# A change to a kernel

A Trainium2 kernel in raw Bass. Each change is traced through the code before it is run; then its result is given, and at the end why.

## The inputs

From the reference program:

~~~python
D_MODEL = 1024
BATCH = 1
SEQ = 512
DEPTH = 2
N_A = max(1, DEPTH // 2)
N_B = DEPTH - N_A
HGRN_HEADS = 8
HGRN_DK = D_MODEL // HGRN_HEADS
HGRN_DV = D_MODEL // HGRN_HEADS
HGRN_FDIM = HGRN_HEADS * HGRN_DK
HGRN_CHUNK = 16
SB_HEADS = 8
SB_HEAD_DIM = 128
SB_DIM = SB_HEADS * SB_HEAD_DIM
SB_QBLOCK = 128
PEER_HEADS = 4
PEER_NKEYS = 128
PEER_N = PEER_NKEYS * PEER_NKEYS
PEER_DK = 256
PEER_TOPK = 16
PEER_TOKEN_BLOCK = 128
NORM_EPS = 1e-6
DEPTH_2 = 1
H_A = 4
DK_A = 128
DV_A = 128
W_A = H_A * DV_A
CONV_W = 4
CHUNK = 64
H_B = 4
R_KV = 128
DV_B = 128
W_B = H_B * DV_B
H_IDX = 8
D_IDX = 64
TOPK_MAX = 256
Q_BLOCK = 128
N_BUCKETS = 32
MAX_EXACT = 16
MAX_DIST = 128
EPS = 1e-6
SPLITS = (3 * W_A, W_A, H_A, H_A, H_B * R_KV, R_KV, W_B, H_IDX * D_IDX, D_IDX, H_IDX)
SPLIT_OFFSETS = (3072 // 2, 2048, 2052, 2056, 2568, 2696, 3208, 3720, 3784)
D_IN = 3792
_drawn_inputs = setup_inputs
def setup_inputs(seed=0):
    out = dict(first_inputs(seed))
    for name, value in second_inputs(seed + 1).items():
        if name != "x":
            out[name + "_2"] = value
    return out
def setup_inputs(seed=0):
    import zlib
    import numpy as np
    out = dict(_drawn_inputs(seed))
    spreads = {}
    factors = {'norm_mix_g': 5.547,
     'norm_ffn_g': 11.333,
     'hgrn_lb_logits': 3.596,
     'hgrn_onorm_g': 7.281,
     'kv_ada_b': 5.399,
     'kv_norm_g': 7.911,
     'final_norm_g': 2.695,
     'b_ada_2': 4.402,
     'g_gdn_2': 27.914,
     'g_kv_2': 8.0,
     'rel_bias_2': 2.828,
     'g_post_2': 10.834}
    for name, (base, spread) in spreads.items():
        noise = np.random.default_rng([zlib.crc32(name.encode()), seed]).standard_normal(out[name].shape)
        drawn = base * np.exp(spread * noise) if base else spread * noise
        out[name] = __import__('jax').numpy.asarray(drawn.astype(out[name].dtype))
    for name, factor in factors.items():
        out[name] = (out[name] * factor).astype(out[name].dtype)
    return out
~~~

## The kernel

This version passes the check below. Parts that the changes do not touch are left out, as marked.

~~~python
from contextlib import ExitStack
import concourse.bass as bass
from concourse import mybir
P = 128
T = 512
NT = T // P
D = 1024
ND = D // P
H = 8
CH = 16
NCH = P // CH
EPS = 1e-6
PH = 4
TOPK = 16
NKEYS = 128
NEXP = NKEYS * NKEYS
SLOTS = PH * TOPK
HA = 4
HB = 4
# ... lines 20 to 26 left out
WCOLS = 512
NRING = 3
VCOLS = 512
VK = 2
NVRING = 5
NPART = 2
# ... lines 33 to 38 stand in the diff
F32 = mybir.dt.float32
I32 = mybir.dt.int32
# ... lines 41 to 51 left out
MOD0, MOD1, MODK, MOD2, NMOD = 0, 48, 96, 112, 136
C_ID, C_ONE, C_GE, C_LE = 0, 1, 2, 3
NCONST = 4
class Chain:
    def __init__(self, eng, sem):
        self.eng, self.sem, self.n = eng, sem, 0
    def __call__(self, ins, but=0):
        self.n += 1
        ins.then_inc(self.sem, 1)
        if self.n > but:
            self.eng.wait_ge(self.sem, self.n - but)
def slab_plan():
# ... lines 64 to 75 stand in the diff
def vector_plan():
    wide = [("ada_w", 0, 6), ("ada_w", 1, 6), ("kv_ada_w", None, 2), ("w_ada_2", 0, 3)]
    return [(name, layer, c, k) for name, layer, n in wide for c in range(0, n * D, VCOLS) for k in range(0, ND, VK)]
# ... lines 79 to 81 left out
def build(nc, io, out, ctx):
    uses = {}
    def sbuf(stack, name, shape, dt=F32):
        uses[name] = uses.get(name, 0) + 1
        if uses[name] > 1:
            name = f"{name}_{uses[name]}"
        return stack.enter_context(nc.sbuf_tensor(name, shape, dt))
    spent = []
    def sems(stack, *names):
        some = [nc.alloc_semaphore(name=n) for n in names]
        stack.callback(spent.extend, some)
        return some
# ... lines 94 to 97 left out
    ps = ctx.enter_context(nc.psum_tensor("ps", [P, 8, 512], F32))
# ... lines 99 to 101 left out
    mod = sbuf(ctx, "mod", [P, NMOD])
    lb = sbuf(ctx, "lb", [P, 2, H])
    h = sbuf(ctx, "h", [P, NT, D])
    xT = sbuf(ctx, "xT", [P, ND, T])
    rows = sbuf(ctx, "rows", [P, 4, D])
    ring = sbuf(ctx, "ring", [P, NRING, ND, WCOLS])
    ident, ones = const[:, C_ID, :], const[:, C_ONE, :]
    suffix, prefix = const[:, C_GE, :], const[:, C_LE, :]
    below, upto, causal = imask[:, 0, :], imask[:, 1, :], imask[:, 2, :]
    def v(name, i=0, n=None):
        a, m = VEC[name]
        return vec[:, a + i:a + i + (m if n is None else n)]
    plan = slab_plan()
    kept_of, first_of = [], {}
# ... lines 116 to 128 stand in the diff
        return ring[:, i % NRING]
# ... lines 130 to 136 stand in the diff
    v_loaded = sems(ctx, *[f"v_loaded{i}" for i in range(NVRING)])
    def load_vslab(eng, i):
        if i < len(vslabs):
            eng.dma_start(vring[:, i % NVRING].rearrange("p k n -> p (k n)"), io["vslabs"][i]).then_inc(v_loaded[i % NVRING], 16)
    def project(name, slab_jobs, vectors=(), after=None, beside=None, banks=range(6)):
        jobs = [(i, job) for i, js in slab_jobs for job in js]
# ... lines 143 to 155 left out
                def _(sp):
                    for i, _ in slab_jobs:
                        n = last_job[i]
                        sp.wait_ge(filled, n + 1)
                        sp.wait_ge(taken[jobs[n][1][1]], order[jobs[n][1][1]].index(n) + 1)
                        load_slab(sp, i + NRING)
                    if nv and not jobs:
                        sp.wait_ge(part_sum, VK * (nv - 4))
                        for i in range(NRING):
                            load_slab(sp, i)
                @block.gpsimd
                def _(pool):
                    for m in range(nv):
                        pool.wait_ge(part_sum, VK * (m + 1))
                        load_vslab(pool, v0 + m + NVRING)
# ... lines 171 to 200 left out
                def _(act):
                    step = Chain(act, act_step)
                    for n, (i, (mms, eng, evac)) in enumerate(jobs):
                        if eng == "act":
                            act.wait_ge(filled, n + 1)
                            evac(nc.scalar, ps[:, banks[n % NBANK], :], step).then_inc(act_out, 1)
                        if beside:
                            beside["act"](act, n)
# ... lines 209 to 262 left out
    def func_out(dst, func, scale=1.0):
# ... lines 264 to 266 left out
    def norm_to_xT(name, mods, work=None):
# ... lines 268 to 309 left out
                def _(pe):
                    for k in range(ND):
                        for t in range(NT):
                            if k == 0:
                                pe.wait_ge(scaled, t + 1)
                            mm = nc.tensor.transpose(ps[:, k, P * t:P * t + P], xn[:, t, P * k:P * k + P], ident)
                        mm.then_inc(turned, 1)
    def root(act, n, x, root_in, root_mid, root_out):
        act.wait_ge(root_in, n + 1)
        nc.scalar.activation(x, x, ACT.Ln).then_inc(root_mid, 1)
        act.wait_ge(root_mid, n + 1)
        nc.scalar.activation(x, x, ACT.Exp, scale=-0.5).then_inc(root_out, 1)
    LOG, CUM, EXPS, PREP, REACH = range(5)
    TURN, OUT, SUM, ROOT, GATE = range(REACH + NCH + 1, REACH + NCH + 6)
# ... lines 324 to 329 left out
    def hgrn_half(st, p, tl, q_all, f_all, v_all, g_all):
# ... lines 331 to 340 left out
        ss = sbuf(st, f"hg{p}_ss", [P, H])
# ... lines 342 to 418 left out
        def dve_side(dve):
# ... lines 420 to 430 left out
            for s in range(HSTEPS):
                for u, k in hgrn_at.get(s, []):
# ... lines 433 to 493 left out
                    elif k == SUM:
                        dve.wait_ge(o_out, 2 * u + 2)
                        step(ve.tensor_reduce(ss[:], f_of[t], AX.X, ALU.add))
                        ve.tensor_scalar(ss[:], ss[:], 1.0 / P, EPS, ALU.mult, ALU.add).then_inc(root_in, 1)
                    elif k == GATE:
                        dve.wait_ge(root_out, u + 1)
                        step(ve.tensor_tensor(q_of[t], q_of[t], ss[:].unsqueeze(2).broadcast_to([P, H, P]), ALU.mult))
                        if t < NT - 1:
                            dve.wait_ge(st_done, u + 1)
# ... lines 503 to 509 stand in the diff
            if not made:
                made.append(side(eng))
            if n >= lag:
                next(made[0], None)
            if n == 31:
                for _ in made[0]:
                    pass
# ... lines 517 to 613 stand in the diff
        asks = [(0, -4, -2)] if p else [(0, -7, -5), (1, -4, -2)]
        stages = {"product": 0, "take": 2, "soft": 2, "top": 4, "sums": 4, "total": 7, "expo": 8, "output": 9, "return": 11}
        at = {"mean": 2, "root": 2, "scale": 3}
        jobs, s = [], 4
# ... lines 618 to 633 left out
        steps = s + 2 * H + 3
# ... lines 635 to 652 left out
        plan = side_plan(p)
# ... lines 654 to 670 left out
    def mix_side(st, p, z, sp_, mask, qr, other_read, finished, bank_free):
        k_all, vs_all = ring[:, 1], ring[:, 2].rearrange("p k n -> p (k n)").rearrange("p (t d) -> p t d", t=NT)
        c0 = 2 * P * p
        own = slice(c0, c0 + 2 * P)
        q_in = xT[:, :, 2 * P - c0:4 * P - c0]
        wide = lambda x: x.rearrange("p (a b) -> p a b", b=2 * P)
        xn = lambda t: q_in[:, 4 * t:4 * t + 4, :]
        width = [2 * P if n <= 2 * p else P for n in range(2 * p + 2)]
        total = sum(width)
# ... lines 680 to 686 stand in the diff
         added, ask_out, made, z_out, small, logs, sp_ready, cs_done, z_sum, weights, o_done, o_out, dve_s) = sems(
# ... lines 688 to 960 left out
    def second_side(st, p, half, whole, frow, frow_loaded, other_read=None, finished=None):
        c0 = 2 * P * p
        own = slice(c0, c0 + 2 * P)
# ... lines 964 to 970 stand in the diff
        (squared, root_in, root_mid, root_out, normed, scaled, turned, turn_act, turn_dve, job_done, act_out, dve_out, dve_s) = sems(
# ... lines 972 to 974 left out
        gain, scale, shift = v("pre_g"), mod[:, MOD2 + 8:MOD2 + 16], mod[:, MOD2:MOD2 + 8]
# ... lines 976 to 1045 left out
        def dve_side(dve):
            step = Chain(dve, dve_s)
            ve = nc.vector
            for s in range(SECOND_STEPS):
# ... lines 1050 to 1068 left out
                for n in second_evac_at.get(s, []):
# ... lines 1070 to 1077 left out
                    elif kind in ON_DVE:
# ... lines 1079 to 1087 left out
                        else:
# ... lines 1089 to 1097 left out
                            ins = ve.scalar_tensor_tensor(half["qkv"][:, i, :], raw[:, 3:3 + 2 * P], cw[:, 3, i:i + 1], tap[:, 0, :],
                                                          ALU.mult, ALU.add)
# ... lines 1100 to 1110 stand in the diff
            hot = sbuf(st, "hot", [P, SLOTS, TOPK])
            cand = hot[:].rearrange("p (h k) i -> p h (k i)", h=PH)
# ... lines 1113 to 1129 left out
            landed = sems(st, *[f"landed{i}" for i in range(GRING)])
            (keys_loaded, made, made_out, scored, taken, routed, dotted, gelu_done, diag_ready, used_pe, sum_out, best_ready,
             exps, shared, dve_s, iota_ready, moved, eye_ready, gated, finished, frow_loaded) = sems(st, *["peer_" + x for x in (
                "keys", "made", "made_out", "scored", "taken", "routed", "dotted", "gelu", "diag", "used_pe", "sum_out", "best",
                "exps", "shared", "dve", "iota", "moved", "eye", "gated", "finished", "frow")])
            table = io["peer_uv"].rearrange("l n d -> (l n) d")
# ... lines 1136 to 1141 stand in the diff
            for w in range(NW):
                if w < NT:
# ... lines 1144 to 1146 left out
            def made_by(w):
                return number["back", w, 1] + 1
            make_at, take_at, score_at = {}, {}, {}
            for w in range(1, NW):
# ... lines 1151 to 1155 left out
                elif w in COLD:
                    at = SLOTS * (w - 1) + SIDE_END
                for m in range(2):
# ... lines 1159 to 1165 stand in the diff
                if half:
# ... lines 1167 to 1179 stand in the diff
                    while done[p] < until:
                        next(programs[p])
# ... lines 1182 to 1270 left out
            with nc.Block() as block:
# ... lines 1272 to 1290 stand in the diff
                            pe.wait_ge(sides[(w - NT) // 2]["ask_out"], H)
# ... lines 1292 to 1296 left out
                    def make(kind, w, m, half):
                        j = number[kind, w, m]
                        bank = 2 + j % 2
                        if half == 0 or kind == "back":
                            if j >= 2:
                                pe.wait_ge(made_out, j - 1)
                            if kind == "back" or w:
# ... lines 1304 to 1309 stand in the diff
                            for k in range(ND):
                                mm = nc.tensor.matmul(ps[:, bank, P * half:P * half + P], slab(Q0_SLABS[g])[:, k, c:c + P],
# ... lines 1312 to 1354 left out
                def _(act):
# ... lines 1356 to 1371 left out
                    def move(w):
                        act.wait_ge(used_pe, SLOTS * (w + 1))
                        for i in range(2):
                            here = slice(HALF * i, HALF * i + HALF)
                            for g in range(2):
                                there = slice(HALF * (i ^ g), HALF * (i ^ g) + HALF)
                                nc.scalar.activation(xk[here, w % 2, 512 * g:512 * g + 512], ps[there, i, :], ACT.Copy).then_inc(moved, 1)
                    for m in range(NQ):
                        take("query", 0, m)
                    for m in range(2):
# ... lines 1382 to 1388 stand in the diff
                            act.wait_ge(shared, shared_by(w, k // TOPK))
                        act.wait_ge(dotted, n + 1)
                        nc.scalar.activation(gelu_of[:, n % 2, :], eye2[:], ACT.Gelu, scale=hid[:, w % 2, k:k + 1]).then_inc(gelu_done, 1)
# ... lines 1392 to 1404 left out
                def _(dve):
                    step = Chain(dve, dve_s)
# ... lines 1407 to 1412 stand in the diff
                        dve.wait_ge(finished, w + 1)
                    nc.vector.tensor_tensor(eye2[:], ident[:, 0:HALF], ident[:, HALF:P], ALU.add).then_inc(eye_ready, 1)
                    pieces = route(0, step)
# ... lines 1416 to 1422 stand in the diff
                            dve.wait_ge(made_out, made_by(w))
                        row_in = got[:, n % GRING, 0, :]
# ... lines 1425 to 1450 left out
    def second_half(halves, whole, gp_row, gain_b, ckvT, score, bias, bias_loaded):
        with ExitStack() as st:
# ... lines 1453 to 1462 left out
            (row_loaded, loaded, wide_ready, brow_done, brow_out, brow_stored, gp_ready, diag_ready, summed, gp_out, squared, normed,
             ckv_turned, dve_s, root_in, root_mid, root_out, frow_seen) = sems(
                st, *["sh_" + x for x in (
# ... lines 1466 to 1472 stand in the diff
            pieces = search(st, halves, whole["ik"], whole["iw"], score, 24, (side["act_out"], 5))
# ... lines 1474 to 1476 left out
            with nc.Block(no_gpsimd_drain=True) as block:
                @block.sync
                def _(sp):
                    sp.sem_inc(frow_seen, 16)
                    sp.dma_start(gain_b[:, 0:136], io["rowvec"][0:1, D:D + 136].broadcast_to([P, 136])).then_inc(row_loaded, 16)
                    for i in range(NSMALL, NSECOND):
                        sp.wait_ge(side["job_done"], i - NSMALL + 1)
                        load_small(sp, q0 + i)
                @block.gpsimd
                def _(pool):
                    pool.dma_start(hot[:], io["by_bucket"]).then_inc(loaded, 16)
                    pool.dma_start(rbias[:], io["rel_bias"]).then_inc(loaded, 16)
                    pool.wait_ge(brow_out, 2 * HB)
                    pool.dma_start(scratch, brow[:]).then_inc(brow_stored, 16)
                    pool.wait_ge(brow_stored, 16)
                    pool.dma_start(bias[:], bass.AP(scratch.tensor, P - 1, [[HB * ZR - 1, P], [ZR, HB], [1, T]])).then_inc(bias_loaded, 16)
# ... lines 1493 to 1571 left out
        pair_made, rel_out, rel_used, best8, dve_s = sems(st, "pair_made", "rel_out", "rel_used", "best8", "search_dve")
# ... lines 1573 to 1634 left out
    def sparse(halves, ckv, ckvT, score, bias, bias_loaded):
        with ExitStack() as st:
# ... lines 1637 to 1647 left out
            LOGIT, PEAK, EXP, SHARE, TURN, SUM, VALUE = range(7)
# ... lines 1649 to 1652 left out
                def _(sp):
                    sp.dma_start(w_uv[:], io["w_uv_2"][0].rearrange("h r d -> r h d")).then_inc(loaded, 16)
                    sp.wait_ge(loaded, 16)
# ... lines 1656 to 1733 left out
    def delta(halves, ba, gain_b, gp_row):
        with ExitStack() as st:
# ... lines 1736 to 1747 left out
                def _(sp):
                    sp.dma_start(levels[:], io["levels"]).then_inc(levels_loaded, 16)
                    for g in range(2):
                        sp.dma_start(w_out[:, g].rearrange("p k n -> p (k n)"), io["slabs"][first_of["out2"] + g]).then_inc(w_out_loaded, 16)
# ... lines 1752 to 1773 left out
                def _(act):
                    nc.scalar.activation(beta[:], ba[:, :, 0:4], ACT.Exp, scale=-1.0).then_inc(pre_act, 1)
                    nc.scalar.activation(egc[:, 0, :], gain_b[:, 128:132], ACT.Exp).then_inc(pre_act, 1)
                    act.wait_ge(pre_ready, 2)
                    nc.scalar.activation(gt[:], gt[:], ACT.Exp, scale=-1.0).then_inc(pre_act, 1)
                    act.wait_ge(pre_act, 3)
                    nc.scalar.activation(gt[:], gt[:], ACT.Ln, bias=1.0).then_inc(pre_act, 1)
                    act.wait_ge(pre_ready, 4)
                    nc.scalar.activation(egc[:], gc[:], ACT.Exp)
                @block.tensor
                def _(pe):
                    pe.wait_ge(pre_ready, 3)
                    nc.tensor.matmul(ps[:, 0, 0:NG], prefix, g[:].rearrange("p t h -> p (t h)"), start=True,
                                     stop=True).then_inc(gc_done, 1)
# ... lines 1788 to 1810 left out
            RAW, ROW, SQUARE, EXPS, NORM, TOKEN, TURN, LA, EYE = range(9)
# ... lines 1812 to 1816 left out
            MIX = LAST + 1
# ... lines 1818 to 1889 left out
                                mm = nc.tensor.matmul(bank(t, 0)[:, a, :], tl["at"][:, a, :], tl["vn"][:, a, :], start=(t == 0),
                                                      stop=True)
# ... lines 1892 to 1956 left out
                def _(sp):
                    for t in range(NT):
                        sp.wait_ge(sigs[t % 2]["ready"], t // 2 + 1)
                        sp.dma_start(out[0, P * t:P * t + P, :], h[:, t, :]).then_inc(stored, 16)
                    sp.wait_ge(stored, 16 * NT)
# ... lines 1962 to 1975 left out
                            step(ve.tensor_tensor(tl["xn"], bank(t, 3), col3(gc[:, t, :]), ALU.subtract))
# ... lines 1977 to 1982 left out
                            ve.tensor_reduce(tl["ss"][:, 0, :], tl["lt"], AX.X, ALU.add)
                            step(ve.tensor_reduce(tl["ss"][:, 1, :], tl["at"], AX.X, ALU.add))
                            ve.tensor_scalar(tl["ss"], tl["ss"], EPS, None, ALU.add).then_inc(sg["root_in"], 1)
# ... lines 1986 to 2005 left out
                            ve.tensor_tensor(tl["at"], bank(t, 0), tl["decay"], ALU.mult)
# ... lines 2007 to 2009 left out
                            ve.tensor_tensor(tl["xn"], eye, bank(t, 1), ALU.subtract).then_inc(sg["x"], 1)
# ... lines 2011 to 2020 left out
                                ve.tensor_tensor(tl["xn"], tl["xn"], bank(t, 2), ALU.subtract)
# ... lines 2022 to 2034 left out
                            ve.tensor_scalar(ss[:, 0, :], ss[:, 0, :], 1.0 / P, EPS, ALU.mult, ALU.add).then_inc(sg["root_in"], 1)
# ... lines 2036 to 2047 left out
                            ve.tensor_scalar(one, one, 1.0 / D, EPS, ALU.mult, ALU.add).then_inc(sg["root_in"], 1)
# ... lines 2049 to 2056 left out
                            ve.tensor_tensor(h[:, t, 512:1024], h[:, t, 512:1024], parts[1], ALU.add).then_inc(sg["ready"], 1)
# ... lines 2058 to 2065 left out
                def _(sp):
                    sp.dma_start(vec[:], io["vec"]).then_inc(loaded, 16)
                    sp.dma_start(const[:], io["const"]).then_inc(loaded, 16)
                    sp.dma_start(imask[:], io["imask"]).then_inc(loaded, 16)
                    sp.dma_start(h[:], io["x"][0].rearrange("(t p) d -> p t d", p=P)).then_inc(h_loaded, 16)
                    sp.wait_ge(loaded, 48)
                    sp.wait_ge(h_loaded, 16)
                @block.gpsimd
                def _(pool):
                    for i in range(NVRING):
                        load_vslab(pool, i)
                @block.scalar
                def _(act):
                    act.wait_ge(loaded, 48)
                    nc.scalar.activation(e[:, 0, :], v("c", 0, 16), ACT.Exp, scale=-1.0).then_inc(powers, 1)
                    act.wait_ge(shifted, 1)
                    nc.scalar.activation(e[:, 1, :], e[:, 1, :], ACT.Exp).then_inc(powers, 1)
# ... lines 2083 to 2099 left out
    with ExitStack() as st:
        q_all = sbuf(st, "q_all", [P, H, T])
        f_all = sbuf(st, "f_all", [P, H, T])
        v_all = sbuf(st, "v_all", [P, NT, D])
# ... lines 2104 to 2110 left out
                    step(nc.vector.tensor_tensor(mod[:, a:b], ps[:, 7, a:b], v("bias", a, b - a), ALU.add))
# ... lines 2112 to 2147 left out
        with ExitStack() as st_b:
            tl = dict(own_tiles, logf=quarter(xT, 2), cum=quarter(xT, 3), qd0=quarter(q_all, 0), kd0=quarter(q_all, 1),
                      ke0=quarter(f_all, 0), qd1=quarter(f_all, 1), kd1=flat_tile(g_all[:, 0, :]), ke1=flat_tile(g_all[:, 1, :]))
# ... lines 2151 to 2190 stand in the diff
    whole = {"ik": kept[:, 0:T], "ckv": kept[:, 512:1024].rearrange("p (t x) -> p t x", t=NT),
             "ba": kept[:, 1024:1056].rearrange("p (t x) -> p t x", t=NT),
# ... lines 2193 to 2198 left out
    half_a = {"qkv": four(slot1[:, 0:3072]), "z_a": four(slot1[:, 3072:4096]), "z_b": four(slot2[:, 0:1024]),
              "q_b": four(slot2[:, 1024:2048]), "iq": four(slot2[:, 2048:3072]), "raw": slot2[:, 3072:3331],
              "tap": four(slot2[:, 3331:3843])}
    with ExitStack() as st:
# ... lines 2203 to 2209 stand in the diff
    import numpy as np
# ... lines 2211 to 2213 left out
    def cols(x, n):
# ... lines 2215 to 2259 left out
~~~

## The check

Each version is built for the chip and then run in the instruction-level simulator with its race detector on. The run must end, and the outputs must be finite and agree with the reference within bounds. A version can fail by a data race, a semaphore race, a deadlock, NaN or inf, wrong values, a read of memory that it has not written, or a refusal by the build. The simulator fills memory that was never written with NaN and refuses most reads of bytes that still belong to an earlier tile.

## Change 1, to the kernel above

~~~diff
--- before.py
+++ after.py
@@ -33,6 +33,8 @@
 NSMALL = 4
 SMALLS = 40
 NSECOND = 31
+MIX_Q = 2 * ND
+SECOND_Q = MIX_Q + 2 * SMALLS
 GRING = 8
 NDIAG = 4
 HALF = P // 2
@@ -64,12 +66,13 @@
     def cut(name, layer, n):
         return [(name, layer, [(WCOLS * i, WCOLS)]) for i in range(n)]
     plan = {"hgrn_in": cut("hgrn_w_in", 0, 8),
-            "hgrn_out": cut("hgrn_w_out", 0, 2), "peer_q0": cut("peer_w_q", 0, 2),
+            "peer_q0": cut("peer_w_q", 0, 2),
             "out2": cut("w_out_2", 0, 2)}
     return plan
 def small_plan():
     wide = [("kv_w", None, 2), ("sb_w_q", 0, 1), ("sb_w_out", 0, 1), ("peer_w_q", 1, 1)]
-    some = [(name, layer, [(c, P)]) for name, layer, n in wide for c in range(0, n * D, P)]
+    some = [("hgrn_w_out", 0, [(c, P)]) for c in range(0, D, P)]
+    some += [(name, layer, [(c, P)]) for name, layer, n in wide for c in range(0, n * D, P)]
     second = [[(2048, 8), (3784, 8)], [(2568, P)], [(3720, 64), (3720, 64)]]
     second += [[(c + P * i, P)] for c, n in ((3208, 4), (0, 12), (1536, 4), (2056, 4), (2696, 4)) for i in range(n)]
     return some + [("w_in_2", 0, pieces) for pieces in second]
@@ -116,13 +119,13 @@
     for key, some in plan.items():
         first_of[key] = len(kept_of)
         kept_of += some
-    in0, out0, q0 = (list(range(first_of[key], first_of[key] + len(plan[key]))) for key in ("hgrn_in", "hgrn_out", "peer_q0"))
-    slabs = in0 + in0 + [q0[0], out0[0], out0[1], None, q0[1]]
-    OUT_SLABS, Q0_SLABS = (17, 18), (16, 20)
+    in0, q0 = (list(range(first_of[key], first_of[key] + len(plan[key]))) for key in ("hgrn_in", "peer_q0"))
+    slabs = in0 + in0 + q0
+    Q0_SLABS = (16, 17)
     w_loaded = sems(ctx, *[f"w_loaded{i}" for i in range(NRING)])
     w_parts = [16 * (i // NRING + 1) for i in range(len(slabs))]
     def load_slab(eng, i):
-        if i >= len(slabs) or slabs[i] is None:
+        if i >= len(slabs):
             return
         eng.dma_start(ring[:, i % NRING].rearrange("p k n -> p (k n)"), io["slabs"][slabs[i]]).then_inc(w_loaded[i % NRING], 16)
     def slab(i):
@@ -130,7 +133,12 @@
     s_loaded = sems(ctx, *[f"s_loaded{i}" for i in range(NSMALL)])
     sring = ring[:, 0].rearrange("p k n -> p (k n)").rearrange("p (b k n) -> p b k n", b=NSMALL, k=ND)
     def load_small(eng, q):
-        i = q % SMALLS if q < 2 * SMALLS else SMALLS + (q - 2 * SMALLS) % NSECOND
+        if q < MIX_Q:
+            i = q % ND
+        elif q < SECOND_Q:
+            i = ND + (q - MIX_Q) % SMALLS
+        else:
+            i = ND + SMALLS + (q - SECOND_Q) % NSECOND
         eng.dma_start(sring[:, q % NSMALL].rearrange("p k n -> p (k n)"), io["small"][i]).then_inc(
             s_loaded[q % NSMALL], 16)
     vslabs = vector_plan()
@@ -503,7 +511,7 @@
                         ve.tensor_tensor(head(v_all[:, t, :]), q_of[t], head(g_all[:, t, :]), ALU.mult).then_inc(gated, 1)
                         dve.wait_ge(gated, u + 1)
                 yield
-        return {"pe": pe_side, "act": act_side, "dve": dve_side}
+        return {"pe": pe_side, "act": act_side, "dve": dve_side, "gated": gated}
     def paced(side, lag):
         made = []
         def beside(eng, n):
@@ -517,97 +525,160 @@
         return beside
     def beside_hgrn(mine, fill):
         for s, _ in enumerate(mine):
-            if s >= 2 and s % 2 == 0:
+            if s:
                 next(fill, None)
         for _ in fill:
             pass
-    BACK_TURN, BACK_JOB, BACK_STEPS = 3, 5, 16
-    def back_half(st, p, v_all, made_rows, h_ready):
+    def front_half(st, p, spread, tmp, xn, ss, norm_a, first_rows, last_rows, h_ready=None, turn=None):
         own = slice(2 * P * p, 2 * P * p + 2 * P)
-        gain = v("onorm_g")
-        spread = sbuf(st, f"hb{p}_spread", [P, ND, P])
-        tmp = sbuf(st, f"hb{p}_tmp", [P, WCOLS])
-        diag_ready, summed, row_out, turned, turn_act, turn_dve, job_done, added, dve_s = sems(
-            st, *[f"hb{p}_{x}" for x in ("diag_ready", "summed", "row_out", "turned", "turn_act", "turn_dve", "job_done", "added", "dve")])
         cols = [mod[:, MOD0 + 16:MOD0 + 24], mod[:, MOD0 + 40:MOD0 + 48],
                 mod[:, MOD1 + 16:MOD1 + 24], mod[:, MOD1 + 40:MOD1 + 48]]
-        jobs = [(g, t) for g in range(2) for t in range(2)]
+        gain, scale, shift = v("ffn_g", 0, 8), mod[:, MOD0 + 32:MOD0 + 40], mod[:, MOD0 + 24:MOD0 + 32]
+        made = first_rows + last_rows
+        (diag_ready, summed, row_out, job_done, added, squared, root_in, root_mid, root_out, scaled, turned, turn_act, turn_dve,
+         dve_s) = sems(st, *[f"fr{p}_{x}" for x in (
+             "diag_ready", "summed", "row_out", "job_done", "added", "squared", "root_in", "root_mid", "root_out", "scaled", "turned",
+             "turn_act", "turn_dve", "dve")])
+        row_at = {3 * i: i for i in range(len(first_rows))}
+        s = 3 * len(first_rows) if turn is None else 5
+        JOB = s
+        NORM = JOB + 2 * ND + 4
+        STEPS = NORM + 8
+        row_at |= {STEPS + 3 * i: len(first_rows) + i for i in range(len(last_rows))}
+        STEPS += 3 * len(last_rows)
         def pe_side(pe):
-            for s in range(BACK_STEPS):
-                if s == 1:
-                    for n, i in enumerate(made_rows):
-                        pe.wait_ge(diag_ready, n + 1)
-                        if n:
-                            pe.wait_ge(row_out, n)
-                        for g in range(2):
-                            mm = nc.tensor.matmul(ps[:, 4 + g, :], ones, spread[:, 4 * g:4 * g + 4, :], start=True, stop=True)
-                        mm.then_inc(summed, 1)
-                if s == BACK_TURN:
-                    pe.wait_ge(row_out, len(made_rows))
-                    for k in range(ND):
-                        for t in range(2):
-                            c = 2 * P * (k % 2) + P * t
-                            mm = nc.tensor.transpose(ps[:, 4 + k // 2, c:c + P], v_all[:, 2 * p + t, P * k:P * k + P], ident)
-                        if k % 2:
-                            mm.then_inc(turned, 1)
-                if s >= BACK_JOB and s < BACK_JOB + 2 * len(jobs):
-                    n, part = divmod(s - BACK_JOB, 2)
-                    g, t = jobs[n]
-                    if n == 0 and part == 0:
+            for s in range(STEPS):
+                if s - 1 in row_at:
+                    n = row_at[s - 1]
+                    pe.wait_ge(diag_ready, n + 1)
+                    if n:
+                        pe.wait_ge(row_out, n)
+                    if n == len(first_rows):
                         pe.wait_ge(turn_act, 4)
                         pe.wait_ge(turn_dve, 4)
-                    if t == 0 and part == 0:
-                        i = OUT_SLABS[g]
-                        pe.wait_ge(w_loaded[i % NRING], w_parts[i])
-                    c0 = 2 * P * p + P * t
-                    for k in range(4 * part, 4 * part + 4):
-                        mm = nc.tensor.matmul(ps[:, 4 + n, :], xT[:, k, c0:c0 + P], slab(OUT_SLABS[g])[:, k, :],
+                    for g in range(2):
+                        mm = nc.tensor.matmul(ps[:, 4 + g, :], ones, spread[:, 4 * g:4 * g + 4, :], start=True, stop=True)
+                    mm.then_inc(summed, 1)
+                if s == 3 and turn is not None:
+                    pe.wait_ge(row_out, len(first_rows))
+                    turn["pe"](pe)
+                if JOB <= s < JOB + 2 * ND:
+                    n, part = divmod(s - JOB, 2)
+                    if part == 0:
+                        if n == 0:
+                            pe.wait_ge(row_out, len(first_rows))
+                            if turn is not None:
+                                pe.wait_ge(turn["act_out"], 4)
+                                pe.wait_ge(turn["dve_out"], 4)
+                        if n >= 4:
+                            pe.wait_ge(added, n - 3)
+                        q = ND * p + n
+                        pe.wait_ge(s_loaded[q % NSMALL], 16 * (q // NSMALL + 1))
+                    w = sring[:, (ND * p + n) % NSMALL]
+                    c0 = 2 * P * p + P * part
+                    for k in range(ND):
+                        mm = nc.tensor.matmul(ps[:, 4 + n % 4, P * part:P * part + P], xT[:, k, c0:c0 + P], w[:, k, :],
                                               start=(k == 0), stop=(k == ND - 1))
                     if part:
                         mm.then_inc(job_done, 1)
+                if s in (NORM + 4, NORM + 5):
+                    pe.wait_ge(scaled, 2)
+                    for j in range(2 * (s - NORM - 4), 2 * (s - NORM - 4) + 2):
+                        for k in range(2):
+                            for t in range(2):
+                                mm = nc.tensor.transpose(ps[:, 4 + j, P * (2 * k + t):P * (2 * k + t) + P],
+                                                         xn[:, t, P * (2 * j + k):P * (2 * j + k) + P], ident)
+                        mm.then_inc(turned, 1)
                 yield
         def act_side(act):
-            for s in range(BACK_STEPS):
-                if s == 2:
-                    for n, i in enumerate(made_rows):
-                        act.wait_ge(summed, n + 1)
-                        nc.scalar.activation(rows[:, i, :], ps[:, 4:6, :].rearrange("p a b -> p (a b)"), ACT.Copy).then_inc(row_out, 1)
-                if s == BACK_TURN + 1:
-                    for k in range(4):
-                        act.wait_ge(turned, k // 2 + 1)
-                        nc.scalar.activation(xT[:, k, own], ps[:, 4 + k // 2, 2 * P * (k % 2):2 * P * (k % 2) + 2 * P], ACT.Copy,
-                                             scale=gain[:, k:k + 1]).then_inc(turn_act, 1)
+            for s in range(STEPS):
+                if s - 2 in row_at:
+                    n = row_at[s - 2]
+                    act.wait_ge(summed, n + 1)
+                    nc.scalar.activation(rows[:, made[n], :], ps[:, 4:6, :].rearrange("p a b -> p (a b)"), ACT.Copy).then_inc(row_out, 1)
+                if s == 4 and turn is not None:
+                    turn["act"](act)
+                if s == NORM:
+                    act.wait_ge(added, ND)
+                    for t in range(2):
+                        ins = nc.scalar.activation(xn[:, t, :], h[:, 2 * p + t, :], ACT.Square, accum_out=ss[:, t:t + 1])
+                    ins.then_inc(squared, 1)
+                if s == NORM + 2:
+                    nc.scalar.preload_act_table_set("natural_log_exp_and_others")
+                    root(act, 0, ss, root_in, root_mid, root_out)
+                if s in (NORM + 6, NORM + 7):
+                    for j in range(2 * (s - NORM - 6), 2 * (s - NORM - 6) + 2):
+                        act.wait_ge(turned, j + 1)
+                        nc.scalar.activation(xT[:, 2 * j, own], ps[:, 4 + j, 0:2 * P], ACT.Identity, bias=shift[:, 2 * j:2 * j + 1],
+                                             scale=norm_a[:, 2 * j:2 * j + 1]).then_inc(turn_act, 1)
                 yield
         def dve_side(dve):
             step = Chain(dve, dve_s)
             ve = nc.vector
-            for s in range(BACK_STEPS):
-                if s == 1:
-                    for n, i in enumerate(made_rows):
-                        if n:
-                            dve.wait_ge(summed, n)
-                        ve.tensor_tensor(spread[:], ident.unsqueeze(1).broadcast_to([P, ND, P]),
-                                         cols[i].unsqueeze(2).broadcast_to([P, ND, P]), ALU.mult).then_inc(diag_ready, 1)
-                if s == BACK_TURN + 1:
-                    for k in range(4, ND):
-                        dve.wait_ge(turned, k // 2 + 1)
-                        ve.tensor_scalar(xT[:, k, own], ps[:, 4 + k // 2, 2 * P * (k % 2):2 * P * (k % 2) + 2 * P], gain[:, k:k + 1],
-                                         None, ALU.mult).then_inc(turn_dve, 1)
-                if s >= BACK_JOB + 3 and (s - BACK_JOB - 3) % 2 == 0 and (s - BACK_JOB - 3) // 2 < len(jobs):
-                    n = (s - BACK_JOB - 3) // 2
-                    g, t = jobs[n]
-                    here = h[:, 2 * p + t, WCOLS * g:WCOLS * g + WCOLS]
+            for s in range(STEPS):
+                if s in row_at:
+                    n = row_at[s]
+                    if n:
+                        dve.wait_ge(summed, n)
+                    ve.tensor_tensor(spread, ident.unsqueeze(1).broadcast_to([P, ND, P]),
+                                     cols[made[n]].unsqueeze(2).broadcast_to([P, ND, P]), ALU.mult).then_inc(diag_ready, 1)
+                if s == 4 and turn is not None:
+                    turn["dve"](dve)
+                if s >= JOB + 3 and (s - JOB - 3) % 2 == 0 and (s - JOB - 3) // 2 < ND:
+                    n = (s - JOB - 3) // 2
+                    here = h[:, 2 * p:2 * p + 2, P * n:P * n + P]
                     dve.wait_ge(job_done, n + 1)
                     if n == 0 and h_ready is not None:
                         dve.wait_ge(h_ready, 16)
+                        dve.wait_ge(row_out, 1)
                     if n:
                         dve.wait_ge(added, n)
-                    if n == 0 and p == 0:
-                        dve.wait_ge(row_out, 1)
-                    step(ve.tensor_tensor(tmp[:], ps[:, 4 + n, :], rows[:, 0, WCOLS * g:WCOLS * g + WCOLS], ALU.mult))
-                    ve.tensor_tensor(here, here, tmp[:], ALU.add).then_inc(added, 1)
+                    step(ve.tensor_tensor(tmp, ps[:, 4 + n % 4, 0:2 * P].rearrange("p (t x) -> p t x", t=2),
+                                          rows[:, 0, P * n:P * n + P].unsqueeze(1).broadcast_to([P, 2, P]), ALU.mult))
+                    ve.tensor_tensor(here, here, tmp, ALU.add).then_inc(added, 1)
+                if s == NORM + 1:
+                    step(ve.tensor_scalar(norm_a, scale, 1.0, None, ALU.add))
+                    step(ve.tensor_tensor(norm_a, norm_a, gain, ALU.mult))
+                    dve.wait_ge(squared, 1)
+                    ve.tensor_scalar(ss, ss, 1.0 / D, EPS, ALU.mult, ALU.add).then_inc(root_in, 1)
+                if s == NORM + 3:
+                    dve.wait_ge(root_out, 1)
+                    for t in range(2):
+                        ve.tensor_scalar(xn[:, t, :], h[:, 2 * p + t, :], ss[:, t:t + 1], None, ALU.mult).then_inc(scaled, 1)
+                if s in (NORM + 6, NORM + 7):
+                    for j in range(2 * (s - NORM - 6), 2 * (s - NORM - 6) + 2):
+                        k = 2 * j + 1
+                        dve.wait_ge(turned, j + 1)
+                        ve.tensor_scalar(xT[:, k, own], ps[:, 4 + j, 2 * P:4 * P], norm_a[:, k:k + 1], shift[:, k:k + 1],
+                                         ALU.mult, ALU.add).then_inc(turn_dve, 1)
                 yield
-        return {"pe": pe_side, "act": act_side, "dve": dve_side, "job_done": job_done}
+        return {"pe": pe_side, "act": act_side, "dve": dve_side, "job_done": job_done, "turn_act": turn_act, "turn_dve": turn_dve,
+                "row_out": row_out, "steps": STEPS}
+    def turn_half(st, p, v_all, ready=None):
+        own = slice(2 * P * p, 2 * P * p + 2 * P)
+        gain = v("onorm_g")
+        turned, act_out, dve_out = sems(st, *[f"tu{p}_{x}" for x in ("turned", "act", "dve")])
+        def pe_part(pe):
+            if ready is not None:
+                for sem, n in ready:
+                    pe.wait_ge(sem, n)
+            for k in range(ND):
+                for t in range(2):
+                    c = 2 * P * (k % 2) + P * t
+                    mm = nc.tensor.transpose(ps[:, 4 + k // 2, c:c + P], v_all[:, 2 * p + t, P * k:P * k + P], ident)
+                if k % 2:
+                    mm.then_inc(turned, 1)
+        def act_part(act):
+            for k in range(4):
+                act.wait_ge(turned, k // 2 + 1)
+                nc.scalar.activation(xT[:, k, own], ps[:, 4 + k // 2, 2 * P * (k % 2):2 * P * (k % 2) + 2 * P], ACT.Copy,
+                                     scale=gain[:, k:k + 1]).then_inc(act_out, 1)
+        def dve_part(dve):
+            for k in range(4, ND):
+                dve.wait_ge(turned, k // 2 + 1)
+                nc.vector.tensor_scalar(xT[:, k, own], ps[:, 4 + k // 2, 2 * P * (k % 2):2 * P * (k % 2) + 2 * P], gain[:, k:k + 1],
+                                        None, ALU.mult).then_inc(dve_out, 1)
+        return {"pe": pe_part, "act": act_part, "dve": dve_part, "act_out": act_out, "dve_out": dve_out}
     SMALL_OF = {"key": 0, "value": H, "query": 2 * H, "back": 3 * H, "ask": 4 * H}
     def side_plan(p):
         each, pitch = (1 if p else 2), 6
@@ -680,7 +751,7 @@
         plan = side_plan(p)
         each, at = plan["each"], plan["at"]
         last_g = H // each
-        q0 = SMALLS * p
+        q0 = MIX_Q + SMALLS * p
         ss = sbuf(st, f"mx{p}_ss", [P, 2])
         norm_a = sbuf(st, f"mx{p}_norm_a", [P, 3, ND])
         (squared, root_in, root_mid, root_out, scaled, turned, turn_act, turn_dve, job_done, key_out, value_out, query_out,
@@ -964,7 +1035,7 @@
         other = xT[:, :, 2 * P - c0:4 * P - c0]
         wide = lambda x: x.rearrange("p (a b) -> p a b", b=2 * P)
         xn = lambda t: other[:, 4 * t:4 * t + 4, :]
-        q0 = 2 * SMALLS + NSECOND * p
+        q0 = SECOND_Q + NSECOND * p
         raw, tap, halo = half["raw"], half["tap"], whole["halo"]
         cw = v("conv").rearrange("p (j c) -> p j c", j=4)
         ss, norm_a = whole["ss"][:, p, :], whole["norm_a"][:, p, :]
@@ -1100,11 +1171,9 @@
                         ins.then_inc(dve_out, 1)
                 yield
         return {"pe": pe_side, "act": act_side, "dve": dve_side, "job_done": job_done, "act_out": act_out, "dve_out": dve_out}
-    def peers(qr, z, sp_, mask, half_a, whole):
+    def peers(qr, kept, z, sp_, mask, half_a, whole):
         with ExitStack() as st:
             got = sbuf(st, "got", [P, GRING, 2, D])
-            norm_to_xT("p0", [(xT, v("ffn_g", 0, 8), mod[:, 32:40], mod[:, 24:32])],
-                       work=got[:, 0:NT // 2].rearrange("p a b d -> p (a b) d"))
             xk = sbuf(st, "xk", [P, 2, D])
             keys = sbuf(st, "keys", [P, 2 * PH, NKEYS])
             sc = rows[:, 0, :].rearrange("p (g n) -> p g n", g=2 * PH)
@@ -1136,6 +1205,7 @@
             NW = 2 * NT
             NQ = PH
             SIDE_END = 53
+            LATE_AT, LATE_END = 15, 50
             COLD = (0, NT, NT + 2)
             order = [(w, k) for w in range(NW) for k in range(SLOTS)]
             jobs = []
@@ -1159,7 +1229,7 @@
                     make_at[at + m] = ("back", w, m, 1)
                 score_at[at + 3] = w
                 if w < NT - 1:
-                    at += 18 if w == 1 else 7
+                    at = LATE_END + 1 if w == 1 else at + 7
                     for m in range(NQ):
                         make_at[at + 2 * m], make_at[at + 2 * m + 1] = ("query", w + 1, m, 0), ("query", w + 1, m, 1)
             for n, (kind, w, m, half) in make_at.items():
@@ -1167,13 +1237,18 @@
                     take_at[n + 1] = (kind, w, m)
             sides = [mix_side(st, 0, z, sp_, mask, qr, (made, made_by(3)), (finished, 2), (taken, 4)),
                      mix_side(st, 1, z, sp_, mask, qr, (made, made_by(5)), (finished, 4), (taken, 6)),
-                     second_side(st, 0, half_a, whole, rows[:, 1, :], frow_loaded, (made, made_by(7)), (finished, 6))]
+                     second_side(st, 0, half_a, whole, rows[:, 1, :], frow_loaded, (made, made_by(7)), (finished, 6)),
+                     front_half(st, 1, kept[:, 0:D].rearrange("p (k x) -> p k x", k=ND),
+                                kept[:, D:D + 2 * P].rearrange("p (t x) -> p t x", t=2), rows[:, 2:4, :],
+                                kept[:, D + 2 * P:D + 2 * P + 2], kept[:, D + 2 * P + 2:D + 2 * P + 10], [1], [2, 3])]
+            late = sides[3]
             side_steps = {}
             for p, first in ((0, 2), (1, 4)):
                 slots = [SLOTS * w + k for w in (first, first + 1) for k in range(7 if w == first else 3, SLOTS if w == first else SIDE_END)]
                 side_steps |= {n: (p, done) for n, done in zip(slots, side_pace(p, len(slots)))}
             slots = [SLOTS * w + k for w in (6, 7) for k in range(7 if w == 6 else 3, SLOTS - 1)]
             side_steps |= {n: (2, done) for n, done in zip(slots, second_pace(len(slots)))}
+            side_steps |= {n: (3, -(-late["steps"] * (n - LATE_AT + 1) // (LATE_END - LATE_AT))) for n in range(LATE_AT, LATE_END)}
             def run_side(programs, done, n):
                 if n in side_steps:
                     p, until = side_steps[n]
@@ -1272,19 +1347,20 @@
                 @block.sync
                 def _(sp):
                     sp.dma_start(keys[:], io["keysT"][0].rearrange("g k n -> k g n")).then_inc(keys_loaded, 16)
-                    for q in range(NSMALL):
-                        load_small(sp, q)
+                    for i in range(ND):
+                        sp.wait_ge(late["job_done"], i + 1)
+                        load_small(sp, ND + i + NSMALL)
                     sp.wait_ge(scored, NT)
                     sp.dma_start(keys[:], io["keysT"][1].rearrange("g k n -> k g n")).then_inc(keys_loaded, 16)
                     for i in range(2 * SMALLS + NSECOND):
                         sp.wait_ge(sides[i // SMALLS]["job_done"], i % SMALLS + 1)
-                        load_small(sp, i + NSMALL)
+                        load_small(sp, MIX_Q + i + NSMALL)
                         if i == 2 * SMALLS - 1:
                             sp.wait_ge(finished, NT)
                             sp.dma_start(rows[:, 1, :], io["rowvec"][0:1, 0:D].broadcast_to([P, D])).then_inc(frow_loaded, 16)
                 @block.tensor
                 def _(pe):
-                    programs, side_done = [side["pe"](pe) for side in sides], [0, 0, 0]
+                    programs, side_done = [side["pe"](pe) for side in sides], [0, 0, 0, 0]
                     def scores(w):
                         pe.wait_ge(made_out, made_by(w) if w else NQ)
                         if w in COLD and w:
@@ -1304,6 +1380,10 @@
                                 pe.wait_ge(taken, max(w, 1))
                         if kind == "query":
                             g = m * 2 // NQ
+                            if w == 2 and half == 0 and m == 0:
+                                pe.wait_ge(late["turn_act"], 4)
+                                pe.wait_ge(late["turn_dve"], 4)
+                                pe.wait_ge(late["row_out"], 3)
                             if w == 0 and half == 0 and m % (NQ // 2) == 0:
                                 pe.wait_ge(w_loaded[Q0_SLABS[g] % NRING], w_parts[Q0_SLABS[g]])
                             c = P * (2 * m % PH + half)
@@ -1382,7 +1462,7 @@
                         take("back", 0, m)
                     exp_gates(0, 0)
                     act.wait_ge(eye_ready, 1)
-                    programs, side_done = [side["act"](act) for side in sides], [0, 0, 0]
+                    programs, side_done = [side["act"](act) for side in sides], [0, 0, 0, 0]
                     for n, (w, k) in enumerate(order):
                         i = n % NDIAG
                         if k % TOPK == 0 and (w in COLD or k == 0):
@@ -1407,6 +1487,8 @@
                     def finish(w):
                         t, mine = w % NT, xk[:, w % 2, :]
                         dve.wait_ge(moved, 4 * (w + 1))
+                        if w == 0:
+                            dve.wait_ge(late["row_out"], 3)
                         nc.vector.tensor_tensor(mine, mine, rows[:, 2 * (w // NT) + 1, :], ALU.mult).then_inc(gated, 1)
                         dve.wait_ge(gated, w + 1)
                         nc.vector.tensor_tensor(h[:, t, :], h[:, t, :], mine, ALU.add).then_inc(finished, 1)
@@ -1416,7 +1498,7 @@
                     for piece in pieces[:FIRST]:
                         piece()
                     pieces = pieces[FIRST:]
-                    programs, side_done = [side["dve"](dve) for side in sides], [0, 0, 0]
+                    programs, side_done = [side["dve"](dve) for side in sides], [0, 0, 0, 0]
                     for n, (w, k) in enumerate(order):
                         if k == 0:
                             pieces += route(w + 1, step) if w < NW - 1 else []
@@ -1466,7 +1548,7 @@
                     "row_loaded", "loaded", "wide_ready", "brow_done", "brow_out", "brow_stored", "gp_ready", "diag_ready", "summed",
                     "gp_out", "squared", "normed", "ckv_turned", "dve", "root_in", "root_mid", "root_out", "frow")])
             side = second_side(st, 1, half_b, whole, rows[:, 1, :], frow_seen)
-            q0 = 2 * SMALLS + NSECOND
+            q0 = SECOND_Q + NSECOND
             ckv = whole["ckv"]
             SQUARE, MEAN, NORM, TURN, TURNED, GATE_A, GATE_QKV = 20, 22, 24, 25, 27, 14, 56
             PIECE = 30
@@ -2151,40 +2233,34 @@
             tl |= {n: sbuf(st_b, "hg_" + n, [P, H, P])[:] for n in ("reach1", "reach2")}
             h_again, = sems(st_b, "h_again")
             side = hgrn_half(st_b, 1, tl, q_all, f_all, v_all, g_all)
-            back = back_half(st_b, 0, v_all, [0], h_again)
+            turn_a = turn_half(st_b, 0, v_all)
+            spread = sbuf(st_b, "fr_spread", [P, ND, P])
+            tmp = sbuf(st_b, "fr_tmp", [P, 2, P])
+            fr_ss, fr_norm = sbuf(st_b, "fr_ss", [P, 2]), sbuf(st_b, "fr_norm_a", [P, ND])
+            front = front_half(st_b, 0, spread[:], tmp[:], v_all[:, 0:2, :], fr_ss[:], fr_norm[:], [0], [], h_again, turn_a)
+            turn_b = turn_half(st_b, 1, v_all, [(side["gated"], 2), (front["turn_act"], 4), (front["turn_dve"], 4)])
             with nc.Block(no_gpsimd_drain=True) as block:
                 @block.sync
                 def _(sp):
                     sp.dma_start(h[:], io["x"][0].rearrange("(t p) d -> p t d", p=P)).then_inc(h_again, 16)
+                    for q in range(NSMALL):
+                        load_small(sp, q)
+                    for i in range(ND):
+                        sp.wait_ge(front["job_done"], i + 1)
+                        load_small(sp, i + NSMALL)
                     sp.wait_ge(h_again, 16)
                 @block.tensor
                 def _(pe):
-                    beside_hgrn(side["pe"](pe), back["pe"](pe))
+                    beside_hgrn(side["pe"](pe), front["pe"](pe))
+                    turn_b["pe"](pe)
                 @block.scalar
                 def _(act):
-                    beside_hgrn(side["act"](act), back["act"](act))
+                    beside_hgrn(side["act"](act), front["act"](act))
+                    turn_b["act"](act)
                 @block.vector
                 def _(dve):
-                    beside_hgrn(side["dve"](dve), back["dve"](dve))
-        with ExitStack() as st_c:
-            back = back_half(st_c, 1, v_all, [1, 2, 3], None)
-            with nc.Block(no_gpsimd_drain=True) as block:
-                @block.sync
-                def _(sp):
-                    sp.wait_ge(back["job_done"], 2)
-                    load_slab(sp, OUT_SLABS[0] + NRING)
-                @block.tensor
-                def _(pe):
-                    for _ in back["pe"](pe):
-                        pass
-                @block.scalar
-                def _(act):
-                    for _ in back["act"](act):
-                        pass
-                @block.vector
-                def _(dve):
-                    for _ in back["dve"](dve):
-                        pass
+                    beside_hgrn(side["dve"](dve), front["dve"](dve))
+                    turn_b["dve"](dve)
     recycle()
     z = sbuf(ctx, "sb_z", [P, 2, 7 * P])
     kept = z[:].rearrange("p a b -> p (a b)")
@@ -2203,7 +2279,7 @@
         qr = sbuf(st, "qr", [P, 2 * PH, 2 * P])
         sp_ = sbuf(st, "sb_sp", [P, 7 * P])
         mask = sbuf(st, "sb_mask", [P, 3 * P])
-        peers(qr, z, sp_, mask, half_a, whole)
+        peers(qr, kept, z, sp_, mask, half_a, whole)
         recycle()
     second_block(half_a, whole)
 def kernel(**inputs):
~~~

### Trace

1. Hunks in order.
 - Constants: `MIX_Q = 16`, `SECOND_Q = 96`.
 - Plans: `hgrn_out` leaves the 512-wide slabs. Eight 128-wide `hgrn_w_out` pieces head the small plan.
 - `slabs` becomes 16 + 2 entries, with `Q0_SLABS = (16, 17)`.
 - `load_small` gets three index ranges.
 - `hgrn_half` also returns `gated`. `beside_hgrn` advances the fill program on every step from 1.
 - `back_half` becomes `front_half` (output product, residual, norm, transpose; banks 4 to 7) plus `turn_half`.
 - `q0` in `mix_side`, `second_side` and `second_half` is shifted.
 - `peers` loses `norm_to_xT` and gains a fourth side, `late`, with `spread`, `tmp`, `ss` and `norm_a` in `kept` and `xn` in `rows[:, 2:4, :]`.
 - Query waits, the `finish` wait and the sync loop change.
 - The second hgrn block runs `front` and `turn_b`; the third block is removed.

2. Large ring. Slab 16 goes to slot 1 and slab 17 to slot 2. The project loop issues `load_slab(sp, i + NRING)`, so i = 13 and 14 load them, and i = 15 asks for 18 and returns. Slot 1 receives 1, 4, 7, 10, 13, 16, which is six loads; `w_parts[16]` = 16·(5+1) = 96. Slot 2 gives the same count. The waits can be met.

3. Small ring indices. The plan has 8 + 40 + 31 = 79 pieces. The hgrn block loads q = 0..3, then 4..11 after `front["job_done"]` 1..8. Front 0 consumes 0..7, leaving 8..11 for `late`. In `peers`, `load_small(sp, ND + i + NSMALL)` loads 12..19. Of these, 12..15 complete `late`, and 16..19 are the first four mix pieces at index 8 + 0..3. The next loop loads 20..130; 127..130 are the four pieces `second_half` expects, because its q0 = 127 and its own loop starts at 4. For q = 8, `q % ND` = 0, correct. Each reload of a slot waits for the job that read it. The host packing lines are left out.

4. Does the small ring in slot 0 overwrite something live in the hgrn block? Slab 15 was the last large slab there, read in an earlier project block. Before the change slot 0 held output slab 18 through this block, so no printed tile lives there. Nothing live is found.

5. Front 0 steps. `turn` is given, so JOB = 5, NORM = 25, STEPS = 33. The diagonal is at DVE step 0, its product at PE 1, its copy at ACT 2. PE turns at 3, ACT and DVE evacuate at 4. Job 0 is at PE 5 and 6, with its DVE add at 8. Job 4 is at PE 13 and waits `added` 1, made at DVE 8. Job 7 is at PE 19 and 20, with its add at 22. ACT squares at 25, DVE scales `ss` at 26, root at 27, DVE scales rows at 28, PE transposes at 29 and 30, evacuations at 31 and 32. Every wait points to an earlier step, and the remainder loop drains the program. No cycle appears.

6. Overlap in front 0. `xn` is `v_all[:, 0:2, :]`. ACT overwrites it only after `act.wait_ge(added, ND)`; the jobs before that waited for all turn evacuations, hence for the transposes that read `v_all`. xT columns 0:256 are rewritten after `turned`, which follows `scaled`, all adds and all products. `wait_ge(h_ready, 16)` protects the reloaded `h`.

7. `turn_b` writes xT columns 256:512, whose quarters 2 and 3 are `logf` and `cum`. Its PE part waits `gated` 2 and both front evacuation counts, so the second unit has finished its gate and banks 4 to 7 are free. The block end then separates it from `peers`.

8. `late` schedule: `turn` is None, so JOB = 3, NORM = 23; the last rows start at steps 31 and 34, and STEPS = 37. At n = 15 the target is ceil(37/35) = 2; at n = 49 it is 37. Query w = 2 begins at n = 51 and also waits `turn_act` 4, `turn_dve` 4 and `row_out` 3. `finish(0)` waits `row_out` 3 before reading row 1. `kept` has 14·128 = 1792 columns and `late` uses 1024 + 256 + 10, so bounds hold.

9. Which rows does `late` read? Its `made` list is [1] + [2, 3]. Row 0 is not rebuilt; it was made by front 0 in the hgrn block. Yet all eight late jobs run `step(ve.tensor_tensor(tmp, ps[...], rows[:, 0, P * n:P * n + P]..., ALU.mult))`. Row 0 must still hold the mixing gate `mod[:, MOD0 + 16:MOD0 + 24]` at n ≥ 15.

10. Does anything in `peers` reuse row 0 before then? The context line is `sc = rows[:, 0, :].rearrange("p (g n) -> p g n", g=2 * PH)`: 8 × 128 = 1024 elements, the whole row. This is the score buffer. Routing of token block 0 starts before the main loop (`pieces = route(0, step)`, then `for piece in pieces[:FIRST]`). In the old order every read of row 0 was in the removed third block, before `peers`. The lines that fill `sc` are left out, but the name, its shape and the early routing place the scores there before slot 15. No printed line moves `sc` or makes row 0 again.

11. Consequence for late job 0: `tmp` = product × row 0, columns 0:128, which now holds key scores of group 0. They differ per partition, while the gate was equal on all. Then `here = here + tmp` writes h for tokens 256:512. Jobs 1 to 7 do the same with groups 1 to 7. Half of the residual stream is corrupted before its norm, queries and every later layer.

12. Could this surface as something else? The bytes were written, so this is not an unwritten read. If DVE alone handles `sc`, its queue and the chained waits order the accesses, and the result is simply wrong data. A scalar-engine writer of `sc` for block 1 would add a race, and a very negative replacement value in `sc` could overflow the square. Those lines are left out.

13. Other new accesses. `xn` in rows 2 and 3 is overwritten by the last rows only at ACT 33 and 36, after PE row products that wait for `turn_act` and `turn_dve` 4, so the transposes are done. The new operands are SBUF or fp32 PSUM on ACT and DVE, which the Trainium skill's PSUM page allows. GpSimd touches none of them. The score banks in `peers` are left out.

14. Weighing: the ring counts, step order and new waits hold. The lifetime of row 0 does not: `late` multiplies by a row that has become the score buffer. It holds on every schedule where routing of block 0 starts before slot 15. The forecast is finite but wrong values, with a race or an overflow as lesser alternatives depending on the hidden `sc` lines.

Verdict before the run: it gives wrong values (chance of passing: 6 in 100).

### Result

The version failed with a data race.

~~~text
PsumBankConflict: PSUM bank conflict (core 0): Activation READ(ps) and the earlier DVE READ(ps) both use PSUM bank 4, partitions 0-31, and nothing orders them: the earlier instruction is DVE instruction #606 and engine Activation is only synchronized with DVE instructions through #605.
Prior Instruction I-3426 : DVE TensorScalarPtr wait:S[fr0_turned]>=1 out=[dt.float32@xT_set+512:[[4096, 128], [1, 256]]] in=[dt.float32@ps_set+2304:[[4096, 128], [1, 256]], dt.float32@fr_norm_a_set+1:[[8, 128], [1, 1]], dt.float32@mod_set+25:[[136, 128], [1, 1]]] op0=AluOpType.mult reverse0=False op1=AluOpType.add reverse1=False apply_transpose=False is_tensor_scalar_addr=False is_scalar_tensor_tensor=False is_tensor_tensor_scan=False negate_second_output=False  update:S[fr0_turn_dve]++1
Current Instruction I-3128 : ACT Activation wait:S[fr0_turned]>=1 out=[dt.float32@xT_set:[[4096, 128], [1, 256]]] in=[dt.float32@ps_set+2048:[[4096, 128], [1, 256]], dt.float32@mod_set+24:[[136, 128], [1, 1]], dt.float32@fr_norm_a_set:[[8, 128], [1, 1]], 0] func=ActivationFunctionType.Identity  update:S[fr0_turn_act]++1
~~~

## Trying a fix

The message names bank 4: the DVE read (I-3426, ps offset 2304, k = 1) is DVE #606, while Activation's read (I-3128, offset 2048, k = 0) is synchronized only through #605. At `NORM + 6` and `NORM + 7` both engines wait for `turned` and read halves of bank `4 + j`. Change 1's even/odd split set this off; disjoint columns still collide. A repair must give each bank one reader: as in `turn_half`, ACT takes k 0 to 3 (banks 4, 5) and DVE 4 to 7 (banks 6, 7), with four increments each. Steps 9 to 11 found a hidden second fault: `late` reads row 0 after `sc` claims it. Row 1 is idle until `finish(0)`, so `late` makes its gate there, then rebuilds rows 1 to 3; `row_out` waits become 4.

~~~diff
--- before.py
+++ after.py
@@ -530,5 +530,5 @@
         for _ in fill:
             pass
-    def front_half(st, p, spread, tmp, xn, ss, norm_a, first_rows, last_rows, h_ready=None, turn=None):
+    def front_half(st, p, spread, tmp, xn, ss, norm_a, first_rows, last_rows, h_ready=None, turn=None, gate_row=0):
         own = slice(2 * P * p, 2 * P * p + 2 * P)
         cols = [mod[:, MOD0 + 16:MOD0 + 24], mod[:, MOD0 + 40:MOD0 + 48],
@@ -596,5 +596,6 @@
                     n = row_at[s - 2]
                     act.wait_ge(summed, n + 1)
-                    nc.scalar.activation(rows[:, made[n], :], ps[:, 4:6, :].rearrange("p a b -> p (a b)"), ACT.Copy).then_inc(row_out, 1)
+                    nc.scalar.activation(rows[:, made[n] or gate_row, :], ps[:, 4:6, :].rearrange("p a b -> p (a b)"),
+                                         ACT.Copy).then_inc(row_out, 1)
                 if s == 4 and turn is not None:
                     turn["act"](act)
@@ -608,8 +609,8 @@
                     root(act, 0, ss, root_in, root_mid, root_out)
                 if s in (NORM + 6, NORM + 7):
-                    for j in range(2 * (s - NORM - 6), 2 * (s - NORM - 6) + 2):
-                        act.wait_ge(turned, j + 1)
-                        nc.scalar.activation(xT[:, 2 * j, own], ps[:, 4 + j, 0:2 * P], ACT.Identity, bias=shift[:, 2 * j:2 * j + 1],
-                                             scale=norm_a[:, 2 * j:2 * j + 1]).then_inc(turn_act, 1)
+                    for k in range(2 * (s - NORM - 6), 2 * (s - NORM - 6) + 2):
+                        act.wait_ge(turned, k // 2 + 1)
+                        nc.scalar.activation(xT[:, k, own], ps[:, 4 + k // 2, 2 * P * (k % 2):2 * P * (k % 2) + 2 * P], ACT.Identity,
+                                             bias=shift[:, k:k + 1], scale=norm_a[:, k:k + 1]).then_inc(turn_act, 1)
                 yield
         def dve_side(dve):
@@ -635,5 +636,5 @@
                         dve.wait_ge(added, n)
                     step(ve.tensor_tensor(tmp, ps[:, 4 + n % 4, 0:2 * P].rearrange("p (t x) -> p t x", t=2),
-                                          rows[:, 0, P * n:P * n + P].unsqueeze(1).broadcast_to([P, 2, P]), ALU.mult))
+                                          rows[:, gate_row, P * n:P * n + P].unsqueeze(1).broadcast_to([P, 2, P]), ALU.mult))
                     ve.tensor_tensor(here, here, tmp, ALU.add).then_inc(added, 1)
                 if s == NORM + 1:
@@ -647,9 +648,8 @@
                         ve.tensor_scalar(xn[:, t, :], h[:, 2 * p + t, :], ss[:, t:t + 1], None, ALU.mult).then_inc(scaled, 1)
                 if s in (NORM + 6, NORM + 7):
-                    for j in range(2 * (s - NORM - 6), 2 * (s - NORM - 6) + 2):
-                        k = 2 * j + 1
-                        dve.wait_ge(turned, j + 1)
-                        ve.tensor_scalar(xT[:, k, own], ps[:, 4 + j, 2 * P:4 * P], norm_a[:, k:k + 1], shift[:, k:k + 1],
-                                         ALU.mult, ALU.add).then_inc(turn_dve, 1)
+                    for k in range(4 + 2 * (s - NORM - 6), 4 + 2 * (s - NORM - 6) + 2):
+                        dve.wait_ge(turned, k // 2 + 1)
+                        ve.tensor_scalar(xT[:, k, own], ps[:, 4 + k // 2, 2 * P * (k % 2):2 * P * (k % 2) + 2 * P],
+                                         norm_a[:, k:k + 1], shift[:, k:k + 1], ALU.mult, ALU.add).then_inc(turn_dve, 1)
                 yield
         return {"pe": pe_side, "act": act_side, "dve": dve_side, "job_done": job_done, "turn_act": turn_act, "turn_dve": turn_dve,
@@ -1241,5 +1241,5 @@
                      front_half(st, 1, kept[:, 0:D].rearrange("p (k x) -> p k x", k=ND),
                                 kept[:, D:D + 2 * P].rearrange("p (t x) -> p t x", t=2), rows[:, 2:4, :],
-                                kept[:, D + 2 * P:D + 2 * P + 2], kept[:, D + 2 * P + 2:D + 2 * P + 10], [1], [2, 3])]
+                                kept[:, D + 2 * P:D + 2 * P + 2], kept[:, D + 2 * P + 2:D + 2 * P + 10], [0], [1, 2, 3], gate_row=1)]
             late = sides[3]
             side_steps = {}
@@ -1384,5 +1384,5 @@
                                 pe.wait_ge(late["turn_act"], 4)
                                 pe.wait_ge(late["turn_dve"], 4)
-                                pe.wait_ge(late["row_out"], 3)
+                                pe.wait_ge(late["row_out"], 4)
                             if w == 0 and half == 0 and m % (NQ // 2) == 0:
                                 pe.wait_ge(w_loaded[Q0_SLABS[g] % NRING], w_parts[Q0_SLABS[g]])
@@ -1489,5 +1489,5 @@
                         dve.wait_ge(moved, 4 * (w + 1))
                         if w == 0:
-                            dve.wait_ge(late["row_out"], 3)
+                            dve.wait_ge(late["row_out"], 4)
                         nc.vector.tensor_tensor(mine, mine, rows[:, 2 * (w // NT) + 1, :], ALU.mult).then_inc(gated, 1)
                         dve.wait_ge(gated, w + 1)
~~~

Each bank now has one evacuating engine in both front halves, and both counts still reach 4. The late gate survives in row 1 until its jobs end; the rebuilt row precedes `finish(0)`. `late` grows from 37 to 40 steps, still drained by n = 49, with no new storage. The left-out score schedule and its PSUM banks remain the main risk: a score read may overlap `late` in banks 4 to 7. Passing is somewhat more likely than failing. Chance of passing: 62 in 100.

The patched version passed the check.

The pass bears out that splitting the transpose evacuation by bank cures the collision. The try's "must" is too strong, since a wait between the two readers would also be a repair. Its "one evacuating engine" holds for the transposes only: DVE still reads banks 4 and 5 for the job products, and waits order those reads before ACT's evacuation. The patched version was not run on a chip. Neither the row-1 gate hunks nor the evacuation split was tested alone, and when `sc` fills row 0 rests on left-out lines. The patch gives up ACT and DVE sharing each bank's evacuation, so DVE's first one now waits for `turned` 3, and `late` makes the gate row a second time.

## Why change 1 failed

The rule is the Trainium skill's PSUM page: two engines may not access one bank × quadrant at once, reads against reads included. It reports this pairing on trn2 as `PSUM_COLLISION`, with mostly wrong data for the readers. Before the change, `back_half` split by bank, `range(4)` against `range(4, ND)`.

For row 0, a value still to be read must be remade or kept elsewhere once its bytes serve another buffer.

The trace in hindsight. The counts of step 5 are right, but it stopped short. It placed "evacuations at 31 and 32" and checked only that waits could be met, not which bank each engine reads. Step 13 closed the PSUM operands as legal for ACT and DVE, which says nothing of simultaneous access. Step 14's "new waits hold" is false, because no wait orders the two readers of a bank, and its forecast of wrong values rested on row 0, not on the collision that the run reported.

The row-0 fault of steps 9 to 11 is likely real but was not seen in a run, as the collision came first. The patched version avoids it: front 0 keeps its gate in row 0, while `late` makes the gate again in row 1, reads it there, and rebuilds rows 1 to 3 after its products.

Step 10 misstates the old order: the removed `back_half` read `rows[:, 0, ...]` in the second hgrn block too (its `p` = 0 half), not only in the third block. Both came before `peers`, so its point about row 0 stands.

The counts in steps 2, 3, 5 and 8 hold for the failing version.

To carry over. When a change re-splits a PSUM evacuation between ScalarE and VectorE, write down the bank each engine reads per group: two readers that nothing orders, such as two released by the same PE semaphore, need different banks (or quadrants), or a wait between them, even on disjoint columns. The same holds where one or both of the accesses are writes.
